# A change to a kernel

A Trainium2 kernel in raw Bass. Each change is traced through the code before it is run; then its result is given, and at the end why.

## The inputs

From the reference program:

~~~python
D_MODEL = 2048
BATCH = 1
SEQ = 256
DEPTH = 2
CTX_LEN = 256
GRID_W = 64
EPS = 1e-6
HEAD_DIM = 128
ATTN_W = 3 * D_MODEL // 4
N_Q_HEADS = ATTN_W // HEAD_DIM
N_KV_HEADS = 4
Q_GROUP = N_Q_HEADS // N_KV_HEADS
KV_W = N_KV_HEADS * HEAD_DIM
ROPE_THETA = 10000.0
Q_BLOCK = 128
POOL_WINDOWS = (2, 4, 8, 16)
POOL_W = D_MODEL // 4
POOL_GROUP = POOL_W // len(POOL_WINDOWS)
EVEN_IN = ATTN_W + 2 * KV_W + POOL_W
EVEN_MIX = ATTN_W + POOL_W
FFT_W = D_MODEL // 2
N_FFT_GROUPS = 4
FFT_GROUP = FFT_W // N_FFT_GROUPS
CONV_W = D_MODEL // 2
CONV_WIDTH = 3
ODD_IN = FFT_W + 3 * CONV_W
ODD_MIX = FFT_W + CONV_W
D_FF = -(-8 * D_MODEL // (3 * 256)) * 256
N_EVEN = (DEPTH + 1) // 2
N_ODD = DEPTH // 2
kernel_name = 'hybrid_attn_pool_fourier_conv_dit'
_drawn_inputs = setup_inputs
def setup_inputs(seed: int = 0) -> dict:
    key = jax.random.key(seed)
    ks = jax.random.split(key, 24)
    nrm = jax.random.normal
    f32 = jnp.float32
    return {
        'x': nrm(ks[0], (BATCH, SEQ, D_MODEL), f32),
        'c': nrm(ks[1], (BATCH, D_MODEL), f32),
        'ctx': nrm(ks[2], (BATCH, CTX_LEN, D_MODEL), f32),
        'c_ctx': nrm(ks[3], (D_MODEL,), f32),
        'norm_g': 1.0 + 0.02 * nrm(ks[4], (DEPTH, 2, D_MODEL), f32),
        'w_mod': nrm(ks[5], (DEPTH, D_MODEL, 6 * D_MODEL), f32) * (0.5 * D_MODEL ** -0.5),
        'b_mod': 0.02 * nrm(ks[6], (DEPTH, 6 * D_MODEL), f32),
        'w_in_even': nrm(ks[7], (N_EVEN, D_MODEL, EVEN_IN), f32) * D_MODEL ** -0.5,
        'w_out_even': nrm(ks[8], (N_EVEN, EVEN_MIX, D_MODEL), f32) * EVEN_MIX ** -0.5,
        'q_norm_g': 1.0 + 0.02 * nrm(ks[9], (N_EVEN, HEAD_DIM), f32),
        'k_norm_g': 1.0 + 0.02 * nrm(ks[10], (N_EVEN, HEAD_DIM), f32),
        'w_pool': nrm(ks[11], (N_EVEN, len(POOL_WINDOWS), POOL_GROUP, POOL_GROUP), f32) * POOL_GROUP ** -0.5,
        'pool_scale': 1.0 + 0.02 * nrm(ks[12], (N_EVEN, POOL_W), f32),
        'w_in_odd': nrm(ks[13], (N_ODD, D_MODEL, ODD_IN), f32) * D_MODEL ** -0.5,
        'w_out_odd': nrm(ks[14], (N_ODD, ODD_MIX, D_MODEL), f32) * ODD_MIX ** -0.5,
        'conv_w': nrm(ks[15], (N_ODD, CONV_WIDTH, CONV_W), f32) * CONV_WIDTH ** -0.5,
        'w_ffn_gate': nrm(ks[16], (DEPTH, D_MODEL, D_FF), f32) * D_MODEL ** -0.5,
        'w_ffn_up': nrm(ks[17], (DEPTH, D_MODEL, D_FF), f32) * D_MODEL ** -0.5,
        'w_ffn_down': nrm(ks[18], (DEPTH, D_FF, D_MODEL), f32) * D_FF ** -0.5,
        'final_g': 1.0 + 0.02 * nrm(ks[19], (D_MODEL,), f32),
    }
def setup_inputs(seed=0):
    import zlib
    import numpy as np
    out = dict(_drawn_inputs(seed))
    spreads = {}
    factors = {'ctx': 3.8,
     'norm_g': 4.27,
     'q_norm_g': 8.0,
     'k_norm_g': 8.0,
     'pool_scale': 8.0,
     'final_g': 2.908}
    for name, (base, spread) in spreads.items():
        noise = np.random.default_rng([zlib.crc32(name.encode()), seed]).standard_normal(out[name].shape)
        drawn = base * np.exp(spread * noise) if base else spread * noise
        out[name] = __import__('jax').numpy.asarray(drawn.astype(out[name].dtype))
    for name, factor in factors.items():
        out[name] = (out[name] * factor).astype(out[name].dtype)
    return out
~~~

## The kernel

This version passes the check below. Parts that the changes do not touch are left out, as marked.

~~~python
from contextlib import ExitStack
from collections import namedtuple
import numpy as np
import concourse.bass as bass
from concourse import mybir
P = 128
D = 2048
KT = D // P
T = 256
NT = T // P
NC = 512
ND = D // NC
DFF = 5632
SLAB_K = 2
RING = 4
N_HEADS, N_KV, HD = 12, 4, 128
# ... lines 17 to 19 left out
START_CHUNKS = 8
MOD_CHUNKS = 6 * D // NC
# ... lines 22 to 30 left out
    def chunk(self, kind, idx, pair, n=8, mods=0, extra=None, both=False):
        c = Chunk(kind, self.w, self.w % RING, self.w // RING, n, self.g, pair, self.uses[pair],
                  tuple(range(self.q, self.q + mods)), idx, extra)
        self.w += n
        self.g += 1
        self.q += mods
        self.uses[pair] += 1
        if both:
            self.uses[1 - pair] += 1
        return c
def moved(c, i, w, g, use, q, idx):
    return c._replace(w0=c.w0 + i * w, round0=c.round0 + i * (w // RING), g=c.g + i * g,
                      use=c.use + i * use, mods=tuple(m + i * q for m in c.mods), idx=c.idx + i * idx)
# ... lines 44 to 53 stand in the diff
        splits = []
        for sp, nch in enumerate(SPLITS):
            mods = 1 if layer == 0 or sp == 0 else 0
# ... lines 57 to 70 left out
def build(nc, x_d, c_d, ctx_d, c_ctx_d, norm_g_d, w_mod_d, b_mod_d, w_in_e_d, w_out_e_d, q_g_d, k_g_d,
# ... lines 72 to 75 left out
    plan, n_slabs = make_plan()
    def slabs(w):
        return w.rearrange("(s j p) (n c) -> n s p j c", p=P, j=SLAB_K, c=NC)
    wv_in_e, wv_out_e = slabs(w_in_e_d[0]), slabs(w_out_e_d[0])
# ... lines 80 to 83 left out
    wv_mod = [slabs(w_mod_d[l]) for l in range(2)]
    even_col = {"q": 0, "k": 3, "v": 4, "u": 5}
    odd_col = {"f": 0, "bg": 2, "cg": 4, "xin": 6}
    with ExitStack() as stack:
        def sb(name, shape, dt=f32):
            return stack.enter_context(nc.sbuf_tensor(name, shape, dt))
        def sem(name):
            return stack.enter_context(nc.semaphore(name))
        x_tok = sb("x_tok", [P, NT, D])
        h_hi, h_lo = sb("h_hi", [P, KT, T], f32r), sb("h_lo", [P, KT, T], f32r)
        m_hi, m_lo = sb("m_hi", [P, KT, T], f32r), sb("m_lo", [P, KT, T], f32r)
        raw = sb("raw", [P, RING, SLAB_K, NC])
        w_hi, w_lo = sb("w_hi", [P, RING, SLAB_K, NC], f32r), sb("w_lo", [P, RING, SLAB_K, NC], f32r)
        mod_raw = sb("mod_raw", [P, RING, SLAB_K, NC])
        acc = sb("acc", [P, 2, NC])
        gate_bc = sb("gate_bc", [P, D])
        scratch = sb("scratch", [P, 6144])
        tables = sb("tables", [P, 2560])
        junk = sb("junk", [P, NC])
        ident, ones = sb("ident", [P, P]), sb("ones", [P, 1])
        rows = sb("rows", [P, 4, P])
        colsA = sb("colsA", [P, P])
        bias_cols = sb("bias_cols", [P, 2 * MOD_CHUNKS, 4])
        mod_cols = sb("mod_cols", [P, 2 * MOD_CHUNKS, 4])
        ctx_cols = sb("ctx_cols", [P, START_CHUNKS, 4])
        silu_c = sb("silu_c", [P, KT, 2])
        s_col = sb("s_col", [P, 2, KT])
# ... lines 111 to 122 left out
        ctx_tok = scratch[:, 0:4096].rearrange("p (t n) -> p t n", t=NT)
# ... lines 124 to 135 left out
        fold = gate_bc[:, 0:1024].rearrange("p (a t d) -> p a t d", a=4, t=NT)
        rope_raw = gate_bc[:, 1024:1536].rearrange("p (a t d) -> p a t d", a=2, t=NT)
        head_g = gate_bc[:, 1536:1792].rearrange("p (a d) -> p a d", a=2)
        pool_mat = tables[:, 0:2048].rearrange("p (g k t) -> p g k t", g=4, k=NT)
        w_pool = tables[:, 2048:2560].rearrange("p (g d) -> p g d", g=4)
# ... lines 141 to 146 left out
        f_sb = scratch[:, 0:2048].rearrange("p (t n) -> p t n", t=NT)
# ... lines 148 to 153 stand in the diff
        def mod_vec(layer, v):
            n = layer * MOD_CHUNKS + v * ND
            return mod_cols[:, n:n + ND, :].rearrange("p n j -> p (n j)")
        bank = [stack.enter_context(nc.psum_tensor(f"bank{i}", [P, NC], f32)) for i in range(8)]
        B_COL, B_A, B_B, B_C = 4, 5, 6, 7
# ... lines 159 to 164 stand in the diff
            sem("start_free"), sem("row_copied"), sem("row_mm"), sem("start_col"))
        pair_freed = [sem("pair0_freed"), sem("pair1_freed")]
        rows_in, x_in, rope_in, tab_in, wpool_in, x_again, fin_in, out_done = (
            sem("rows_in"), sem("x_in"), sem("rope_in"), sem("tab_in"), sem("wpool_in"),
            sem("x_again"), sem("fin_in"), sem("out_done"))
        c_in, c_t = sem("c_in"), sem("c_t")
        ident_ready, cols_t, cols_ready, silu_ready = (
            sem("ident_ready"), sem("cols_t"), sem("cols_ready"), sem("silu_ready"))
        sq_done, rms_ready, norm_x, norm_t, norm_hf, norm_hi, h_ready = (
            sem("sq_done"), sem("rms_ready"), sem("norm_x"), sem("norm_t"), sem("norm_hf"), sem("norm_hi"),
            sem("h_ready"))
# ... lines 176 to 185 left out
        hid_t, hid_hi, hid_lo = sem("hid_t"), sem("hid_hi"), sem("hid_lo")
# ... lines 187 to 196 left out
        HID_CREDIT = 2
# ... lines 198 to 202 left out
        def norm_groups(k):
            if k == 0:
# ... lines 205 to 217 stand in the diff
        def _(sp):
            sp.wait_ge(cols_ready, 4)
            for src, r in ((c_d.rearrange("b (k p) -> (b k) p", p=P), 0),
                           (c_ctx_d.rearrange("(k p) -> k p", p=P), 16)):
                sp.dma_start(rows[r:r + 16, 3, :], src).then_inc(c_in, 16)
            for src, a, r, n in ((norm_g_d.rearrange("l s (k p) -> (l s k) p", p=P), 0, 0, 64),
                                 (conv_w_d.rearrange("o j (k p) -> (o j k) p", p=P), 0, 64, 24),
                                 (pool_scale_d.rearrange("o (k p) -> (o k) p", p=P), 0, 88, 4),
# ... lines 226 to 242 stand in the diff
                    with sp.Fori(0, len(gu)) as i:
                        for c, view in zip(gu[0], (wv_gate, wv_up)):
                            load(moved(c, i, 16, 2, 1, 0, 1), view[layer], first + i)
# ... lines 246 to 252 stand in the diff
                if c.idx == 0:
                    sp.wait_ge(pv_done, 24)
                    sp.dma_start(x_tok[:, :, :], x_d[0].rearrange("(t p) n -> p t n", p=P)) \
                      .then_inc(x_again, 16)
# ... lines 257 to 268 left out
        def _(pool):
            def load_mod(view, n, s, slot):
                pool.dma_start(mod_raw[:, slot, :, :], view[n, s]).then_inc(mod_full[slot], 16)
            pool.memset(ident[:, :], 0.0).then_inc(ident_ready, 1)
            pool.wait_ge(ident_ready, 1)
            pool.affine_select(out=ident[:, :], in_=ident[:, :], compare_op=ALU.not_equal, fill=1.0,
                               base=0, pattern=[[-1, P]], channel_multiplier=1).then_inc(ident_ready, 1)
# ... lines 276 to 289 stand in the diff
                        pool.wait_ge(mod_step, (i + q0) * 16 + 2 * (s - RING + 1))
                        load_mod(wv_mod[layer], i + n0, s, s % RING)
# ... lines 292 to 298 left out
        def _(pe):
            drained = {}
            def take(b, reader, value):
                if b in drained:
                    pe.wait_ge(*drained[b])
                drained[b] = (reader, value)
            pe.wait_ge(ident_ready, 2)
            pe.wait_ge(cols_ready, 4)
            pe.wait_ge(c_in, 32)
            pe.transpose(bank[B_B][:, 0:P], rows[:, 3, :], ident[:, :]).then_inc(c_t, 1)
            pe.wait_ge(rows_in, 16 * 5)
            for a in range(3):
# ... lines 311 to 342 stand in the diff
                    pe.wait_ge(norm_x, n + 1)
                    take(b, norm_hf, n + 1)
                    for j in range(2):
                        for t in range(NT):
                            op = pe.transpose(bank[b][:, j * T + t * P:j * T + (t + 1) * P],
# ... lines 348 to 356 stand in the diff
                for j in range(4):
# ... lines 358 to 363 stand in the diff
                    groups.append((*both, 1 - c.pair))
                for _, _, pair in groups:
                    if not isinstance(c.use, int) or c.use > 0:
                        pe.wait_ge(pair_freed[pair], c.use)
                for s in range(c.n):
# ... lines 369 to 387 stand in the diff
                    mod_columns(prev.mods[-1], acc_slot(prev))
                if s == 4 and c is not None and len(c.mods) == 2:
                    mod_columns(c.mods[0], c.mods[0] % 2)
            def gate_columns(layer, v, n, value):
                take(B_C, gb_in, value)
                g = mod_vec(layer, v)
                if n == 0:
                    pe.wait_ge(mod_col_done, layer * MOD_CHUNKS + (v + 1) * ND - START_CHUNKS)
# ... lines 396 to 400 left out
            def transposes(bk, src, count, sem_):
# ... lines 402 to 408 stand in the diff
                    pe.wait_ge(pt_in, u + 1)
                    take(B_C, mix_lo, u + 1)
# ... lines 411 to 428 left out
            def q_turn(c, t):
# ... lines 430 to 440 stand in the diff
                        take(B_B, kt_in, s + 1)
                        transposes(B_B, lambda j: k_tmp[:, s, j * P:(j + 1) * P], 4, kt_t)
                    if n >= 3 and s in (5, 7):
# ... lines 444 to 452 stand in the diff
                    pe.wait_ge(pair_freed[prev.pair], prev.use + 1)
                    pe.wait_ge(tab_in, 16)
                    pe.wait_ge(pair_freed[0], pool_use[0])
                    for g in range(4):
                        for k in range(NT):
                            op = pe.matmul(bank[g // 2][:, (g % 2) * T:(g % 2 + 1) * T],
# ... lines 459 to 464 stand in the diff
            pe.wait_ge(pair_freed[1], pool_use[1])
# ... lines 466 to 470 left out
            def res_side(c, prev, layer, v, s):
                nonlocal gates_made
                mods_at(c, prev, s)
# ... lines 474 to 480 stand in the diff
                prev = c
# ... lines 482 to 586 left out
        def _(act):
# ... lines 588 to 591 left out
            def hi(c, s):
                slot = (c.slot0 + s) % RING
                if not isinstance(c.w0, int) or c.w0 + s >= RING:
                    act.wait_ge(slab_free, c.w0 + (s - RING + 1))
                act.wait_ge(raw_full[slot], (c.round0 + (c.slot0 + s) // RING + 1) * 16)
                act.activation(w_hi[:, slot, :, :], raw[:, slot, :, :], ACT.Copy).then_inc(hi_done, 1)
            squared = summed = 0
            def square(which, t, n):
                nonlocal squared
                if squared:
                    act.wait_ge(sq_done, squared)
# ... lines 603 to 631 stand in the diff
                    at(s)
# ... lines 633 to 635 left out
            def norm_scaled(k, n, g, which):
                act.wait_ge(rms_ready, which + 1 if k == 0 else k + 2)
                if n >= 2:
                    act.wait_ge(norm_t, n - 1)
                for t in range(NT):
                    op = act.activation(x_norm[:, n % 2, t, :], norm_source(which)[:, t, g * T:(g + 1) * T],
                                        ACT.Copy, scale=rms[:, which, t:t + 1])
                op.then_inc(norm_x, 1)
            def norm_his(k, groups):
                every = norm_groups(k)
                for n, g, which in groups:
                    act.wait_ge(norm_hf, n + 1)
                    act.activation((h_hi, m_hi)[which][:, 2 * g:2 * g + 2, :], hf[:, n % 2, :, :], ACT.Copy) \
                       .then_inc(norm_hi, 1)
                    ahead = n - every[0][0] + 2
                    if ahead < len(every):
                        norm_scaled(k, *every[ahead])
            def norm_start(k):
                for group in norm_groups(k)[:2]:
                    norm_scaled(k, *group)
                norm_his(k, norm_first(k))
# ... lines 657 to 665 left out
            def unit(i):
# ... lines 667 to 682 left out
                if 0 <= i - 7 < 24:
                    u = i - 7
                    act.wait_ge(pv_done, u + 1)
                    h, t = 4 * (u // 8) + u % 4, (u // 4) % 2
# ... lines 687 to 694 stand in the diff
                        for t in range(NT):
                            op = act.activation(k_tmp[:, t, :], bank[t][:, :], ACT.Copy)
# ... lines 697 to 730 left out
                       .then_inc(qt_in, 1)
# ... lines 732 to 741 stand in the diff
                    hi(even_out[0], i - 16)
# ... lines 743 to 780 left out
            def res_phase(chunks, first_at, start):
                prev = None
                for c in chunks:
                    chunk(c, (lambda s: res_at(prev, s)) if prev else first_at, start if prev is None else 0)
                    prev = c
                if "gate" in prev.extra:
                    gate_copy(prev.idx)
                return prev._replace(extra=prev.extra.replace("gate", ""))
# ... lines 789 to 887 left out
        def _(dve):
            steps = 0
            def own(op):
                nonlocal steps
                op.then_inc(v_self, 1)
                steps += 1
            def own_wait():
                dve.wait_ge(v_self, steps)
            def lo(c, s):
                slot = (c.slot0 + s) % RING
# ... lines 898 to 910 stand in the diff
                op = dve.tensor_copy(bias_cols[:, l * MOD_CHUNKS:(l + 1) * MOD_CHUNKS, :].rearrange(
                    "p n j -> p (n j)"), bank[B_A][:, (1 + l) * P:(1 + l) * P + 96])
            op.then_inc(cols_ready, 1)
# ... lines 914 to 928 left out
            def stream_rms(which, sq_count, count):
                dve.wait_ge(sq_done, sq_count)
                ms = msq[:, which, :]
                own(dve.tensor_reduce(ms, sumsq[:, which, :, :], AX.X, ALU.add))
                own_wait()
                own(dve.tensor_scalar(ms, ms, 1.0 / D, EPS, ALU.mult, ALU.add))
# ... lines 935 to 943 stand in the diff
                    for n, g, which in pair:
                        if n >= 2:
                            dve.wait_ge(h_ready, n - 1)
                        dve.wait_ge(norm_t, n + 1)
                        for j in range(2):
                            ft = 2 * g + j
                            op = dve.tensor_scalar(hf[:, n % 2, j, :], bank[B_A + n % 2][:, j * T:(j + 1) * T],
                                                   s_col[:, which, ft:ft + 1], shifts[which][:, ft:ft + 1],
                                                   ALU.mult, ALU.add)
                        op.then_inc(norm_hf, 1)
                    for n, g, which in pair:
                        dve.wait_ge(norm_hi, n + 1)
                        hi_, lo_ = ((h_hi, h_lo), (m_hi, m_lo))[which]
# ... lines 957 to 1003 stand in the diff
                    if k == 0:
# ... lines 1005 to 1011 left out
            def chunk(c, at, start=0):
                total, done = 8 * len(c.mods), 0
# ... lines 1014 to 1025 stand in the diff
            def mod_out(q):
                dve.wait_ge(mod_mm, q + 1)
                dve.tensor_tensor(mod_cols[:, q + START_CHUNKS, :], bank[B_COL][:, 0:4],
                                  bias_cols[:, q + START_CHUNKS, :], ALU.add).then_inc(mod_col_done, 1)
            def mods_at(c, prev, s):
                if s == 4 and prev is not None and prev.mods:
                    mod_out(prev.mods[-1])
                if s == 7 and c is not None and len(c.mods) == 2:
                    mod_out(c.mods[0])
# ... lines 1035 to 1046 stand in the diff
                own_wait()
# ... lines 1048 to 1069 left out
            def unit(i):
# ... lines 1071 to 1085 left out
                if 0 <= i - 4 < 24:
# ... lines 1087 to 1090 left out
                    dve.tensor_scalar(probs[:, b, :], probs[:, b, :], p_inv[:, b:b + 1], None, ALU.mult) \
# ... lines 1092 to 1099 stand in the diff
                        dve.wait_ge(slab_free, prev.w0 + prev.n)
# ... lines 1101 to 1119 left out
                if n >= 3 and s in (4, 6):
# ... lines 1121 to 1124 left out
                    head_norm(q_tmp[:, t, :], t)
# ... lines 1126 to 1140 stand in the diff
                                         in0=bank[2 + g // 2][:, (g % 2) * T:(g % 2 + 1) * T],
                                         scalar=pscale_cols[:, g:g + 1],
                                         in1=m_hi[:, N_HEADS + g, :].bitcast(f32),
                                         op0=ALU.mult, op1=ALU.subtract).then_inc(mix_lo, 1)
# ... lines 1145 to 1162 left out
            def res_phase(chunks, first_at, start):
                prev = None
                for c in chunks:
                    def at(s, prev=prev):
                        if prev is None:
                            first_at(s)
                        else:
                            mods_at(c, prev, s)
                            if s == 3:
                                residual(prev)
                    chunk(c, at, start if prev is None else 0)
                    prev = c
                return prev
            def last_residual(prev, nxt):
                if nxt is not None:
                    prefill(nxt)
                residual(prev)
# ... lines 1180 to 1186 stand in the diff
                    dve.wait_ge(hid_hi, 2 * h + t + 1)
# ... lines 1188 to 1190 left out
                    dve.tensor_tensor(lo_, bank[B_A + t][:, :].rearrange("p (k q) -> p k q", k=4), hi_,
                                      ALU.subtract).then_inc(hid_lo, 1)
# ... lines 1193 to 1349 left out
~~~

## The check

Each version is built for the chip and then run in the instruction-level simulator with its race detector on. The run must end, and the outputs must be finite and agree with the reference within bounds. A version can fail by a data race, a semaphore race, a deadlock, NaN or inf, wrong values, a read of memory that it has not written, or a refusal by the build. The simulator fills memory that was never written with NaN and refuses most reads of bytes that still belong to an earlier tile.

## Change 1, to the kernel above

~~~diff
--- before.py
+++ after.py
@@ -44,10 +44,12 @@
 def make_plan():
     p = Plan()
     plan = {}
-    plan["even_in"] = [p.chunk("k", 0, 0, mods=2, both=True), p.chunk("v", 0, 0, mods=2, both=True),
+    plan["even_in"] = [p.chunk("k", 0, 0, both=True), p.chunk("v", 0, 0, mods=2, both=True),
                        p.chunk("q", 0, 0, mods=2), p.chunk("q", 1, 1, mods=1),
                        p.chunk("q", 2, 0, mods=1), p.chunk("u", 0, 1, mods=1)]
     plan["pool_use"] = (p.pair_use(0), p.uses[1])
+    plan["rest_mods"] = (p.q, p.q + 1)
+    p.q += 2
     plan["even_out"] = [p.chunk("res", n, n % 2, mods=1, extra="stats gate") for n in range(ND)]
     h = 0
     for layer in range(2):
@@ -148,6 +150,9 @@
         y_conv = scratch[:, 0:1024].rearrange("p (c t) -> p c t", c=4)
         odd_tmp = scratch[:, 3072:4096].rearrange("p (t n) -> p t n", t=NT)
         dft1 = scratch[:, 5120:6144].rearrange("p (q n) -> p q n", q=2)
+        start_raw = [mod_raw[:, s, :, :] for s in range(RING)] + \
+            [v[:, i * 1024:(i + 1) * 1024].rearrange("p (j n) -> p j n", j=SLAB_K)
+             for v in (gate_bc, tables) for i in range(2)]
         norm_cols = colsA[:, 0:64]
         conv_cols = colsA[:, 64:88]
         pscale_cols = colsA[:, 88:92]
@@ -159,6 +164,7 @@
         raw_full = [sem(f"raw_full{i}") for i in range(RING)]
         hi_done, lo_done, slab_free = sem("hi_done"), sem("lo_done"), sem("slab_free")
         mod_full = [sem(f"mod_full{i}") for i in range(RING)]
+        start_full = mod_full + [sem(f"start_full{i}") for i in range(RING, 8)]
         mod_step = sem("mod_step")
         mod_mm, mod_col_done = sem("mod_mm"), sem("mod_col_done")
         start_free, row_copied, row_mm, start_col = (
@@ -205,13 +211,15 @@
                 return [(n, n // 2, n % 2) for n in range(16)]
             return [(16 + 8 * (k - 1) + g, g, 0) for g in range(8)]
         def norm_first(k):
-            return norm_groups(k)[:4 if k == 0 else 2]
+            return norm_groups(k)[:2]
+        def start_groups(i):
+            return norm_groups(0)[4 * i:4 * i + 4]
         def norm_side(k, s):
-            if k == 0:
-                return norm_groups(0)[4 + 2 * s:6 + 2 * s]
             return norm_groups(k)[2 + 2 * s:4 + 2 * s]
         def norm_source(which):
             return (x_tok, ctx_tok)[which]
+        def start_col_chunk(m):
+            return m // 2 + ND * (m % 2)
         def acc_slot(c):
             return 0 if c.kind == "gate" else c.mods[-1] % 2
         @block.sync
@@ -226,17 +234,26 @@
                                  (b_mod_d[0].rearrange("(k p) -> k p", p=P), 1, 0, 96),
                                  (b_mod_d[1].rearrange("(k p) -> k p", p=P), 2, 0, 96)):
                 sp.dma_start(rows[r:r + n, a, :], src).then_inc(rows_in, 16)
-            sp.wait_ge(start_free, 4)
-            sp.dma_start(x_tok[:, :, :], x_d[0].rearrange("(t p) n -> p t n", p=P)).then_inc(x_in, 16)
-            sp.wait_ge(start_free, 8)
-            sp.dma_start(ctx_tok, ctx_d[0].rearrange("(t p) n -> p t n", p=P)).then_inc(x_in, 16)
-            sp.wait_ge(start_free, 32)
             def load(c, view, col, row0=0):
                 for s in range(c.n):
-                    if not isinstance(c.w0, int) or c.w0 + s >= RING:
-                        sp.wait_ge(lo_done, c.w0 + (s - RING + 1))
-                    slot = (c.slot0 + s) % RING
-                    sp.dma_start(raw[:, slot, :, :], view[col, row0 + s]).then_inc(raw_full[slot], 16)
+                    load_slab(c, s, view[col, row0 + s])
+            def load_slab(c, s, src):
+                if not isinstance(c.w0, int) or c.w0 + s >= RING:
+                    sp.wait_ge(lo_done, c.w0 + (s - RING + 1))
+                slot = (c.slot0 + s) % RING
+                sp.dma_start(raw[:, slot, :, :], src).then_inc(raw_full[slot], 16)
+            keys = plan["even_in"][0]
+            for m in range(START_CHUNKS):
+                for s in range(RING, 8):
+                    if m > 0:
+                        sp.wait_ge(start_free, 8 * (m - 1) + s + 1)
+                    sp.dma_start(start_raw[s], wv_mod[0][start_col_chunk(m), s]).then_inc(start_full[s], 16)
+                if m == 0:
+                    sp.dma_start(x_tok[:, :, :], x_d[0].rearrange("(t p) n -> p t n", p=P)).then_inc(x_in, 16)
+                    sp.dma_start(ctx_tok, ctx_d[0].rearrange("(t p) n -> p t n", p=P)).then_inc(x_in, 16)
+                else:
+                    load_slab(keys, m - 1, wv_in_e[even_col["k"], m - 1])
+            load_slab(keys, 7, wv_in_e[even_col["k"], 7])
             def ffn(layer):
                 first = 0
                 for gu, down in plan[f"ffn{layer}"]:
@@ -246,7 +263,7 @@
                     for c in down:
                         load(c, wv_down[layer], c.idx, 2 * first)
                     first += len(gu)
-            for c in plan["even_in"]:
+            for c in plan["even_in"][1:]:
                 load(c, wv_in_e, even_col[c.kind] + c.idx)
             for c in plan["even_out"]:
                 load(c, wv_out_e, c.idx)
@@ -276,14 +293,14 @@
             for s in range(RING):
                 load_mod(wv_mod[0], 0, s, s)
             with pool.Fori(0, ND - 1) as i:
-                for s in range(16):
-                    pool.wait_ge(start_free, i * 16 + s + 1)
-                    n, t = [(i, s + 4), (i + 4, s - 4), (i + 1, s - 12)][(s >= 4) + (s >= 12)]
-                    load_mod(wv_mod[0], n, t, s % RING)
-            for s in range(16):
-                pool.wait_ge(start_free, (ND - 1) * 16 + s + 1)
-                n, t = [(ND - 1, s + 4), (START_CHUNKS - 1, s - 4), (START_CHUNKS, s - 12)][(s >= 4) + (s >= 12)]
-                load_mod(wv_mod[0], n, t, s % RING)
+                for b, n in ((0, i + ND), (1, i + 1)):
+                    for s in range(RING):
+                        pool.wait_ge(start_free, i * 16 + (8 * b + s + 1))
+                        load_mod(wv_mod[0], n, s, s)
+            for b, n in ((0, START_CHUNKS - 1), (1, START_CHUNKS)):
+                for s in range(RING):
+                    pool.wait_ge(start_free, (ND - 1) * 16 + 8 * b + s + 1)
+                    load_mod(wv_mod[0], n, s, s)
             def stream(layer, n0, count, q0):
                 with pool.Fori(0, count) as i:
                     for s in range(8):
@@ -311,32 +328,24 @@
                 op = pe.transpose(bank[B_A][:, a * P:(a + 1) * P], rows[:, a, :], ident[:, :])
             op.then_inc(cols_t, 1)
             pe.wait_ge(silu_ready, 2)
-            with pe.Fori(0, ND) as i:
-                def matvec(b, half):
-                    if half == 0:
-                        pe.wait_ge(row_copied, 2 * i + b + 1)
-                    for s in range(4 * half, 4 * half + 4):
-                        pe.wait_ge(mod_full[s % RING], (i * 4 + (2 * b + s // RING + 1)) * 16)
-                        for j in range(SLAB_K):
-                            k = SLAB_K * s + j
-                            op = pe.matmul(bank[b][0:2, :], silu_c[:, k, :], mod_raw[:, s % RING, j, :],
-                                           start=(k == 0), stop=(k == KT - 1))
-                        op.then_inc(start_free, 1)
-                def row_to_cols(b):
-                    pe.wait_ge(row_copied, 2 * i + b + 3)
-                    pe.wait_ge(start_col, 2 * i + b + 1)
-                    for j in range(4):
-                        op = pe.matmul(bank[B_COL][:, 2 * j:2 * j + 2], acc[0:2, b, j * P:(j + 1) * P],
-                                       ident[0:2, 0:2], start=True, stop=True)
-                    op.then_inc(row_mm, 1)
-                matvec(0, 0)
-                matvec(0, 1)
-                matvec(1, 0)
-                row_to_cols(0)
-                matvec(1, 1)
-                row_to_cols(1)
-            drained[B_COL] = (start_col, 2 * ND + 1)
-            drained[B_A] = (cols_ready, 5)
+            def matvec(m):
+                if m > 0:
+                    pe.wait_ge(row_copied, m)
+                for s in range(8):
+                    pe.wait_ge(start_full[s], (m + 1) * 16)
+                    for j in range(SLAB_K):
+                        k = SLAB_K * s + j
+                        op = pe.matmul(bank[B_C][0:2, :], silu_c[:, k, :], start_raw[s][:, j, :],
+                                       start=(k == 0), stop=(k == KT - 1))
+                    op.then_inc(start_free, 1)
+            def row_to_cols(m):
+                pe.wait_ge(row_copied, m + 1)
+                if m > 0:
+                    pe.wait_ge(start_col, m)
+                for j in range(4):
+                    op = pe.matmul(bank[B_COL][:, 2 * j:2 * j + 2], acc[0:2, m % 2, j * P:(j + 1) * P],
+                                   ident[0:2, 0:2], start=True, stop=True)
+                op.then_inc(row_mm, 1)
             def norm_turn(groups):
                 for n, _, _ in groups:
                     b = B_A + n % 2
@@ -348,9 +357,8 @@
                                               x_norm[:, n % 2, t, j * P:(j + 1) * P], ident[:, :])
                     op.then_inc(norm_t, 1)
             def h_waits(k):
-                per = 2 if k == 0 else 1
                 base = norm_groups(k)[0][0]
-                return {s: [(h_ready, base + per * (s + 1))] for s in range(8)}
+                return {s: [(h_ready, base + s + 1)] for s in range(8)}
             def mod_columns(q, slot):
                 take(B_COL, mod_col_done, q + 1)
                 pe.wait_ge(mod_step, (q + 1) * 16)
@@ -358,6 +366,20 @@
                     op = pe.matmul(bank[B_COL][:, j:j + 1], acc[:, slot, j * P:(j + 1) * P], ones[:, :],
                                    start=True, stop=True)
                 op.then_inc(mod_mm, 1)
+            def gemm_slab(c, s, groups):
+                pe.wait_ge(lo_done, c.w0 + s + 1)
+                slot = (c.slot0 + s) % RING
+                for j in range(SLAB_K):
+                    k = SLAB_K * s + j
+                    for a_hi, a_lo, pair in groups:
+                        for t in range(NT):
+                            ps = bank[2 * pair + t][:, :]
+                            ah, al = a_hi[:, k, t * P:(t + 1) * P], a_lo[:, k, t * P:(t + 1) * P]
+                            last = s == c.n - 1 and j == SLAB_K - 1
+                            pe.matmul(ps, ah, w_hi[:, slot, j, :], start=(k == 0), stop=False)
+                            pe.matmul(ps, ah, w_lo[:, slot, j, :], start=False, stop=False)
+                            op = pe.matmul(ps, al, w_hi[:, slot, j, :], start=False, stop=last)
+                op.then_inc(slab_free, 1)
             def gemm(c, hi, lo, side, ready=None, both=None):
                 groups = [(hi, lo, c.pair)]
                 if both:
@@ -369,19 +391,7 @@
                     if ready and s in ready:
                         for w in ready[s]:
                             pe.wait_ge(*w)
-                    pe.wait_ge(lo_done, c.w0 + s + 1)
-                    slot = (c.slot0 + s) % RING
-                    for j in range(SLAB_K):
-                        k = SLAB_K * s + j
-                        for a_hi, a_lo, pair in groups:
-                            for t in range(NT):
-                                ps = bank[2 * pair + t][:, :]
-                                ah, al = a_hi[:, k, t * P:(t + 1) * P], a_lo[:, k, t * P:(t + 1) * P]
-                                last = s == c.n - 1 and j == SLAB_K - 1
-                                pe.matmul(ps, ah, w_hi[:, slot, j, :], start=(k == 0), stop=False)
-                                pe.matmul(ps, ah, w_lo[:, slot, j, :], start=False, stop=False)
-                                op = pe.matmul(ps, al, w_hi[:, slot, j, :], start=False, stop=last)
-                    op.then_inc(slab_free, 1)
+                    gemm_slab(c, s, groups)
                     side(s)
             def mods_at(c, prev, s):
                 if s == 0 and prev is not None and prev.mods:
@@ -402,7 +412,24 @@
                 for j in range(count):
                     op = pe.transpose(bank[bk][:, j * P:(j + 1) * P], src(j), ident[:, :])
                 op.then_inc(sem_, 1)
-            norm_turn(norm_first(0))
+            def key_slab(s):
+                pe.wait_ge(h_ready, 2 * s + 2)
+                gemm_slab(plan["even_in"][0], s, [(h_hi, h_lo, 0), (m_hi, m_lo, 1)])
+            drained[B_A] = (cols_ready, 5)
+            for i in range(ND):
+                matvec(2 * i)
+                if i > 0:
+                    key_slab(2 * i - 2)
+                row_to_cols(2 * i)
+                matvec(2 * i + 1)
+                if i > 0:
+                    key_slab(2 * i - 1)
+                row_to_cols(2 * i + 1)
+                norm_turn(start_groups(i))
+            drained[B_COL] = (start_col, START_CHUNKS)
+            drained[B_C] = (row_copied, START_CHUNKS)
+            for s in range(6, 8):
+                key_slab(s)
             def unit(i):
                 if 0 <= i - 3 < 24:
                     u = i - 3
@@ -430,11 +457,9 @@
                 pe.wait_ge(rope_done, 4 + 2 * c + t + 1)
                 take(B_COL, qt_in, 2 * c + t + 1)
                 transposes(B_COL, lambda j: q_tmp[:, t, j * P:(j + 1) * P], 4, qt_t)
-            prev = None
-            for n, c in enumerate(plan["even_in"]):
+            prev = plan["even_in"][0]
+            for n, c in enumerate(plan["even_in"][1:], 1):
                 def side(s, c=c, n=n, prev=prev):
-                    if n == 0:
-                        norm_turn(norm_side(0, s))
                     mods_at(c, prev, s)
                     if n == 2 and s < 4:
                         pe.wait_ge(rope_done, s + 1)
@@ -444,9 +469,9 @@
                         q_turn(n - 3, (s - 5) // 2)
                     if n >= 4:
                         unit(8 * (n - 4) + s)
-                gemm(c, h_hi, h_lo, side, h_waits(0) if n == 0 else None, both=(m_hi, m_lo) if n < 2 else None)
+                gemm(c, h_hi, h_lo, side, both=(m_hi, m_lo) if n < 2 else None)
                 prev = c
-            pool_use = plan["pool_use"]
+            pool_use, rest = plan["pool_use"], plan["rest_mods"]
             for i in range(16, 28):
                 mods_at(None, prev, i - 16)
                 if i == 24:
@@ -459,6 +484,7 @@
                                            u_sb[:, k, g * P:(g + 1) * P], pool_mat[:, g, k, :],
                                            start=(k == 0), stop=(k == NT - 1))
                     op.then_inc(pool_mm, 1)
+                    mod_columns(rest[0], rest[0] % 2)
                 unit(i)
             pe.wait_ge(pair_freed[0], pool_use[0] + 1)
             pe.wait_ge(wpool_in, 16)
@@ -474,7 +500,7 @@
                 if "gate" in c.extra and s == 4:
                     gate_columns(layer, v, c.idx, gates_made + 1)
                     gates_made += 1
-            prev = None
+            prev = plan["even_out"][0]._replace(mods=rest[1:])
             for c in plan["even_out"]:
                 gemm(c, m_hi, m_lo, lambda s: res_side(c, prev, 0, 2, s),
                      {0: [(mix_lo, EVEN_MIX)]} if c.idx == 0 else None)
@@ -603,29 +629,6 @@
                 squared += 1
                 act.activation(junk[:, :], norm_source(which)[:, t, n * NC:(n + 1) * NC], ACT.Square,
                                accum_out=sumsq[:, which, t, n:n + 1]).then_inc(sq_done, 1)
-            def start_rows(first, end):
-                with act.Fori(first, end) as i:
-                    for b in range(2):
-                        act.wait_ge(start_free, (2 * i + b + 1) * 8)
-                        act.wait_ge(row_mm, 2 * i + b + 1)
-                        act.activation(acc[0:2, b, :], bank[b][0:2, :], ACT.Copy).then_inc(row_copied, 1)
-            start_rows(0, 2)
-            act.wait_ge(x_in, 32)
-            for which in range(2):
-                for t in range(NT):
-                    for n in range(ND):
-                        square(which, t, n)
-            act.dma_start(head_g[:, 0, :], q_g_d[0:1, :].broadcast_to([P, HD])).then_inc(rope_in, 16)
-            act.dma_start(head_g[:, 1, :], k_g_d[0:1, :].broadcast_to([P, HD])).then_inc(rope_in, 16)
-            act.dma_start(rope_raw[:, 0, :, :], rope_cos_d.rearrange("(t p) d -> p t d", p=P)) \
-               .then_inc(rope_in, 16)
-            act.dma_start(rope_raw[:, 1, :, :], rope_sin_d.rearrange("(t p) d -> p t d", p=P)) \
-               .then_inc(rope_in, 16)
-            start_rows(2, ND)
-            for s in range(RING):
-                hi(plan["even_in"][0], s)
-            act.dma_start(pool_mat, pool_mat_d.rearrange("g (k p) t -> p g k t", p=P)).then_inc(tab_in, 16)
-            act.dma_start(w_pool, w_pool_d[0].rearrange("g c d -> c g d")).then_inc(wpool_in, 16)
             def chunk(c, at, start=0):
                 for s in range(start, c.n):
                     hi(c, s)
@@ -687,8 +690,6 @@
                     act.activation(m_hi[:, h, t * P:(t + 1) * P], bank[B_C][:, 0:P], ACT.Copy) \
                        .then_inc(mix_hi, 1)
             def even_at(n, prev, s):
-                if 8 * n + s >= 4:
-                    norm_his(0, norm_side(0, 8 * n + s - 4))
                 if n == 1:
                     if s == 3:
                         act.wait_ge(slab_free, prev.w0 + prev.n)
@@ -732,10 +733,42 @@
                 if n >= 4:
                     unit(8 * (n - 4) + s)
             even_in, even_out = plan["even_in"], plan["even_out"]
-            norm_start(0)
-            prev = None
-            for n, c in enumerate(even_in):
-                chunk(c, lambda s: even_at(n, prev, s), RING if n == 0 else 0)
+            def start_row(m):
+                act.wait_ge(start_free, (m + 1) * 8)
+                if m >= 2:
+                    act.wait_ge(row_mm, m - 1)
+                act.activation(acc[0:2, m % 2, :], bank[B_C][0:2, :], ACT.Copy).then_inc(row_copied, 1)
+            for i in range(ND):
+                start_row(2 * i)
+                if i == 0:
+                    for which in range(2):
+                        act.wait_ge(x_in, 32)
+                        for t in range(NT):
+                            for n in range(ND):
+                                square(which, t, n)
+                else:
+                    hi(even_in[0], 2 * i)
+                start_row(2 * i + 1)
+                if i == 0:
+                    for s in range(2):
+                        hi(even_in[0], s)
+                    for group in norm_groups(0)[:2]:
+                        norm_scaled(0, *group)
+                else:
+                    hi(even_in[0], 2 * i + 1)
+                norm_his(0, start_groups(i))
+            act.wait_ge(start_free, 8 * START_CHUNKS)
+            act.dma_start(head_g[:, 0, :], q_g_d[0:1, :].broadcast_to([P, HD])).then_inc(rope_in, 16)
+            act.dma_start(head_g[:, 1, :], k_g_d[0:1, :].broadcast_to([P, HD])).then_inc(rope_in, 16)
+            act.dma_start(rope_raw[:, 0, :, :], rope_cos_d.rearrange("(t p) d -> p t d", p=P)) \
+               .then_inc(rope_in, 16)
+            act.dma_start(rope_raw[:, 1, :, :], rope_sin_d.rearrange("(t p) d -> p t d", p=P)) \
+               .then_inc(rope_in, 16)
+            act.dma_start(pool_mat, pool_mat_d.rearrange("g (k p) t -> p g k t", p=P)).then_inc(tab_in, 16)
+            act.dma_start(w_pool, w_pool_d[0].rearrange("g c d -> c g d")).then_inc(wpool_in, 16)
+            prev = even_in[0]
+            for n, c in enumerate(even_in[1:], 1):
+                chunk(c, lambda s: even_at(n, prev, s))
                 prev = c
             for i in range(16, 32):
                 if i < 16 + RING:
@@ -898,13 +931,9 @@
                 dve.wait_ge(hi_done, c.w0 + s + 1)
                 dve.tensor_tensor(w_lo[:, slot, :, :], raw[:, slot, :, :], w_hi[:, slot, :, :].bitcast(f32),
                                   ALU.subtract).then_inc(lo_done, 1)
-            dve.memset(ones[:, :], 1.0)
+            dve.memset(ones[:, :], 1.0).then_inc(hid_lo, HID_CREDIT)
             for a in (3, 0, 1, 2):
                 dve.memset(rows[:, a, :], 0.0).then_inc(cols_ready, 1)
-            dve.memset(junk[:, 0:1], 0.0).then_inc(row_copied, 2)
-            dve.memset(junk[:, 1:2], 0.0).then_inc(row_mm, 2)
-            dve.memset(junk[:, 2:3], 0.0).then_inc(start_col, 1)
-            dve.memset(junk[:, 3:4], 0.0).then_inc(hid_lo, HID_CREDIT)
             dve.wait_ge(cols_t, 1)
             dve.tensor_copy(colsA[:, :], bank[B_A][:, 0:P])
             for l in range(2):
@@ -935,9 +964,9 @@
                 own_wait()
                 rsqrt(rms[:, which, :], ms, NT)
                 dve.tensor_copy(junk2[:, :], rms[:, which, :]).then_inc(rms_ready, 1)
-            def scale_col(which, norm_w, scale):
-                own(dve.scalar_tensor_tensor(out=s_col[:, which, :], in0=scale, scalar=1.0, in1=norm_w,
-                                             op0=ALU.add, op1=ALU.mult))
+            def scale_col(which, norm_w, scale, tiles=slice(0, KT)):
+                own(dve.scalar_tensor_tensor(out=s_col[:, which, tiles], in0=scale[:, tiles], scalar=1.0,
+                                             in1=norm_w[:, tiles], op0=ALU.add, op1=ALU.mult))
                 own_wait()
             def norm_step(groups, shifts):
                 for pair in (groups[0:2], groups[2:4]):
@@ -957,47 +986,18 @@
                         dve.tensor_tensor(lo_[:, 2 * g:2 * g + 2, :], hf[:, n % 2, :, :],
                                           hi_[:, 2 * g:2 * g + 2, :].bitcast(f32), ALU.subtract) \
                            .then_inc(h_ready, 1)
-            def start_cols(first, end):
-                with dve.Fori(first, end) as i:
-                    for b in range(2):
-                        dve.wait_ge(row_mm, 2 * i + b + 3)
-                        both = bank[B_COL][:, 0:8].rearrange("p (j v) -> p j v", v=2)
-                        n = i + 4 * b
-                        dve.tensor_tensor(mod_cols[:, n, :], both[:, :, 0], bias_cols[:, n, :], ALU.add)
-                        dve.tensor_tensor(ctx_cols[:, n, :], both[:, :, 1], bias_cols[:, n, :], ALU.add) \
-                           .then_inc(start_col, 1)
-            dve.wait_ge(cols_ready, 5)
-            start_cols(0, 2)
-            for which in range(2):
-                stream_rms(which, 8 * (which + 1), which + 1)
-            dve.wait_ge(rope_in, 64)
-            def halves(ap):
-                return ap.rearrange("p (b h q) -> p b h q", b=2, h=2)
-            for a in range(2):
-                g = head_g[:, a, :]
-                for t in range(NT):
-                    dve.tensor_tensor(fold[:, 2 * a, t, :], rope_raw[:, 0, t, :], g, ALU.mult)
-                    for h in range(2):
-                        op = dve.tensor_tensor(halves(fold[:, 2 * a + 1, t, :])[:, :, h, :],
-                                               halves(rope_raw[:, 1, t, :])[:, :, h, :],
-                                               halves(g)[:, :, 1 - h, :], ALU.mult)
-            own(op)
-            start_cols(2, ND)
-            for s in range(RING):
-                lo(plan["even_in"][0], s)
-            dve.wait_ge(start_col, 2 * ND + 1)
             def norm_w(layer, sub):
                 o = (2 * layer + sub) * KT
                 return norm_cols[:, o:o + KT]
             def mod_slab(q, sl, slot, strict):
-                dve.wait_ge(mod_full[sl % RING], (q * 2 + (2 * START_CHUNKS + sl // RING + 1)) * 16)
+                dve.wait_ge(mod_full[sl % RING], (q * 2 + (START_CHUNKS + sl // RING + 1)) * 16)
                 if sl == 0:
                     if strict:
                         dve.wait_ge(mod_mm, q)
                     elif q >= 2:
                         dve.wait_ge(mod_mm, q - 1)
                     else:
-                        dve.wait_ge(row_mm, 2 * ND + 2)
+                        dve.wait_ge(row_mm, START_CHUNKS)
                 for j in range(SLAB_K):
                     k = SLAB_K * sl + j
                     w = mod_raw[:, sl % RING, j, :]
@@ -1014,12 +1014,12 @@
                 strict = c.kind == "gate" or c is plan["odd_in"][0]
                 for s in range(start, c.n):
                     lo(c, s)
+                    at(s)
                     until = total * (s - start + 1) // (c.n - start)
                     for m in range(done, until):
                         q = c.mods[m // 8]
                         mod_slab(q, m % 8, 0 if c.kind == "gate" else q % 2, strict)
                     done = until
-                    at(s)
             def prefill(c, first=0, end=PRE):
                 for s in range(first, end):
                     lo(c, s)
@@ -1035,12 +1035,45 @@
             even_in, even_out = plan["even_in"], plan["even_out"]
             ctx_scale = ctx_cols[:, ND:2 * ND, :].rearrange("p n j -> p (n j)")
             ctx_shift = ctx_cols[:, 0:ND, :].rearrange("p n j -> p (n j)")
-            scale_col(0, norm_w(0, 0), mod_vec(0, 1))
-            scale_col(1, norm_w(0, 0), ctx_scale)
             start_shifts = (mod_vec(0, 0), ctx_shift)
-            norm_step(norm_first(0), start_shifts)
+            def start_cols(m):
+                n = start_col_chunk(m)
+                both = bank[B_COL][:, 0:8].rearrange("p (j v) -> p j v", v=2)
+                dve.wait_ge(row_mm, m + 1)
+                dve.tensor_tensor(mod_cols[:, n, :], both[:, :, 0], bias_cols[:, n, :], ALU.add)
+                dve.tensor_tensor(ctx_cols[:, n, :], both[:, :, 1], bias_cols[:, n, :], ALU.add) \
+                   .then_inc(start_col, 1)
+            dve.wait_ge(cols_ready, 5)
+            for i in range(ND):
+                start_cols(2 * i)
+                if i == 0:
+                    for which in range(2):
+                        stream_rms(which, 8 * (which + 1), which + 1)
+                else:
+                    lo(even_in[0], 2 * i)
+                start_cols(2 * i + 1)
+                dve.wait_ge(start_col, 2 * i + 2)
+                for which, scale in ((0, mod_vec(0, 1)), (1, ctx_scale)):
+                    scale_col(which, norm_w(0, 0), scale, slice(4 * i, 4 * i + 4))
+                if i == 0:
+                    lo(even_in[0], 0)
+                lo(even_in[0], 2 * i + 1)
+                norm_step(start_groups(i), start_shifts)
+            def halves(ap):
+                return ap.rearrange("p (b h q) -> p b h q", b=2, h=2)
             def heads(ap):
                 return ap.rearrange("p (h d) -> p h d", h=4)
+            def fold_tables():
+                dve.wait_ge(rope_in, 64)
+                for a in range(2):
+                    g = head_g[:, a, :]
+                    for t in range(NT):
+                        dve.tensor_tensor(fold[:, 2 * a, t, :], rope_raw[:, 0, t, :], g, ALU.mult)
+                        for h in range(2):
+                            op = dve.tensor_tensor(halves(fold[:, 2 * a + 1, t, :])[:, :, h, :],
+                                                   halves(rope_raw[:, 1, t, :])[:, :, h, :],
+                                                   halves(g)[:, :, 1 - h, :], ALU.mult)
+                own(op)
             def head_rms(i):
                 own(dve.tensor_scalar(head_ms[:, :, :], head_sq[:, i:i + 2, :], 1.0 / HD, EPS, ALU.mult,
                                       ALU.add))
@@ -1092,8 +1125,8 @@
                        .then_inc(probs_done, 1)
             def even_at(n, prev, s):
                 nonlocal roped
-                if 8 * n + s >= 4:
-                    norm_step(norm_side(0, 8 * n + s - 4), start_shifts)
+                if n == 1 and s == 0:
+                    fold_tables()
                 mods_at(plan["even_in"][n], prev, s)
                 if n == 1:
                     if s == 3:
@@ -1126,15 +1159,19 @@
                     rope(q_tmp[:, t, :], t, 0).then_inc(rope_done, 1)
                 if n >= 4:
                     unit(8 * (n - 4) + s)
-            prev = None
-            for n, c in enumerate(even_in):
-                chunk(c, lambda s: even_at(n, prev, s), RING if n == 0 else 0)
+            prev = even_in[0]
+            for n, c in enumerate(even_in[1:], 1):
+                chunk(c, lambda s: even_at(n, prev, s))
                 prev = c
+            rest = plan["rest_mods"]
             for i in range(16, 32):
                 if i < 16 + RING:
                     lo(even_out[0], i - 16)
                 mods_at(None, prev, i - 16)
                 unit(i)
+                if i == 28:
+                    mod_out(rest[0])
+                mod_slab(rest[(i - 16) // 8], (i - 16) % 8, rest[(i - 16) // 8] % 2, False)
             for g in range(4):
                 dve.wait_ge(mix_hi, 24 + 2 * (g // 2) + 2)
                 dve.scalar_tensor_tensor(out=m_lo[:, N_HEADS + g, :],
@@ -1180,7 +1217,12 @@
                 if nxt is not None:
                     prefill(nxt, PRE, RING)
                 mods_at(None, prev, 4)
-            prev = res_phase(even_out, lambda s: dve.wait_ge(x_again, 16) if s == 7 else None, RING)
+            def first_out(s):
+                if s == 4:
+                    mod_out(rest[1])
+                if s == 7:
+                    dve.wait_ge(x_again, 16)
+            prev = res_phase(even_out, first_out, RING)
             last_residual(prev, plan["ffn0"][0][0][0][0])
             def hid_lo_half(h, i):
                 for t in range(NT):
~~~

### Trace

1. Hunks in order.
- Plan: `k` loses its 2 mods. `rest_mods` takes two queue numbers before `even_out`.
- `start_raw`: 4 slots of `mod_raw`, plus 2 halves of `gate_bc` and columns 0:2048 of `tables`. `start_full` adds 4 semaphores.
- Helpers: `norm_first`, `start_groups`, `start_col_chunk`.
- SP: start slabs 4..7, x, ctx, then the key slabs interleaved.
- Pool: slabs 0..3 of each start chunk.
- PE: unrolled `matvec` (bank 7), `row_to_cols` (bank 4), key GEMM on banks 0..3, `norm_turn` on banks 5/6; `mod_columns(rest[0])` at i=24; `prev` seeded for `even_out`.
- ACT: unrolled rows, squares, `hi`, norms; table DMAs moved after them.
- DVE: credit memsets removed, `scale_col` sliced, `at(s)` moved before the mod slabs, `fold_tables` moved, rest mods in the tail, `first_out`.

2. Queue numbers. Old even_in used 2+2+2+1+1+1=9. New: v (0,1), q (2,3), 4, 5, u 6, rest (7,8); even_out still starts at 9. Parities and later slots are unchanged.

3. Does each start chunk reach its slabs? `start_col_chunk` gives 0,4,1,5,2,6,3,7. Pool trip i=0 loads column 4 after `start_free` 1..4 and column 1 after 9..12. Trip i=2 loads columns 6 and 3. The tail loads column 7 after 49..52 and column 8 after 57..60. SP loads slab s of m after `8*(m-1)+s+1`, the release of the same slot. Each `start_full[s]` has had m+1 loads at chunk m, which `(m + 1) * 16` asks for. Each slot's next DMA is issued only after its previous one was awaited, so one semaphore never counts two in-flight DMAs of a slot; the Trainium skill's DMA page warns that such sharing can release a wait early.

4. `mod_full` afterwards: eight loads for chunks 0..7, and the ninth is column 8 slab 0. `mod_slab(0, 0)` waits `(0+8+0+1)*16`, the ninth; slab 4 waits for the tenth. Pool's stream starts at slab 4 as before.

5. Removed credits. `row_copied`, `row_mm`, `start_col` now start at 0. `matvec(m)` waits `row_copied` m, so bank 7 has been copied. `row_to_cols(m)` waits m+1, and `start_col` m for bank 4. ACT row m waits `row_mm` m-1, so `acc[m%2]` was read by row m-2. DVE `start_cols(m)` waits m+1. Mod slabs 0 and 1 wait `row_mm` 8 before overwriting `acc`. `hid_lo` still gets HID_CREDIT, from the memset of `ones`. The junk memsets had no reader.

6. Deadlock at i=0? SP at m=1 needs `start_free` 8, then issues key slab 0; at m=2 it needs 16, then slab 1. PE runs matvec 0, columns 0, matvec 1, columns 1, with nothing waiting on a key slab. ACT: row 0, 16 squares, row 1, then `hi` 0 and 1. DVE: columns 0, two `stream_rms` (sq_done 8, 16), columns 1, `lo` 0, 1, norms. Nothing closes a cycle.

7. Middle trip i=2. PE matvec 4, then `key_slab(2)`: h_ready 6 and lo_done 3. DVE trip 1 ended at h_ready 8 and lo_done 4. ACT `hi(4)` follows row 4 (start_free 40); SP loads key slab 4 at m=5, after 40 and lo_done 1, and `slab_free` 1 came from `key_slab(0)` in trip 1. `hi(5)` needs start_free 48 and slab_free 2, both past. Last trip: `hi(7)` needs slab_free 4, that is `key_slab(3)` of trip 2, and the final SP load needs lo_done 4. Slabs 6 and 7 follow the last `norm_turn` at h_ready 14 and 16. All eight are loaded, rounded and multiplied once.

8. Norm pipeline. Group n is (n//2, n%2), so slab s needs n=2s+1, h_ready 2s+2: matches. Trip i uses feature tiles 4i..4i+3, shift chunk i and scale chunk 4+i, both made by columns 2i and 2i+1. The DVE page says same-engine RAW needs a semaphore: `dve.wait_ge(start_col, 2 * i + 2)` covers `mod_cols` and `ctx_cols`, and `own_wait` covers `s_col`. `norm_his` issues n+2, so group 4 is in `x_norm` before trip 1; its wait is norm_t 3, satisfied in trip 0. `norm_turn` at n=0 takes bank 5 through cols_ready 5; bank 6 was last used by the c transpose, whose consumer comes before `silu_ready`, awaited by PE.

9. Can a table DMA overwrite slabs still being multiplied? `act.wait_ge(start_free, 8 * START_CHUNKS)` comes before the head, rope, pool matrix and w_pool DMAs. `fold_tables` waits rope_in 64 at v slab 0, so `fold` over `gate_bc` is behind the same point. The first rope is at n=1, s≥3. That suspicion is closed.

10. x and ctx load with no start_free wait now. The old waits also placed them after `silu_ready`. The code that computes silu, and the aliases on scratch, are left out; nothing printed uses `x_tok` or scratch 0:4096 earlier. Placement of `hf` and `x_norm` is left out too, but `gate_bc` and `tables` show other tenants only for later data.

11. `at(s)` before the mod slabs. With two mods, mods[0] completes after s=3; PE needs it at side(4), and DVE's `mod_out` comes at s=7. With one, prev's last mod is complete before the chunk begins, and `mod_out` is at s=4, after PE side(0). A gate chunk's strict wait needs PE's `mod_columns` for the mod before, which PE runs ahead of this chunk. No printed `at` needs the slabs of its own s.

12. Tail. DVE i=16..23 makes q=7 in slot 1, with sl 0 waiting mod_mm 6, from side(0) of u. PE i=16 does q=6, DVE i=20 writes it out. PE i=24 does `mod_columns(7)`, waiting mod_step 128 (DVE i=23) and mod_col_done 7 (i=20). Could DVE need PE i≥24 before finishing i=23? It handles probs u=19 there; PE's score work for that index precedes 24, as far as printed. `pool_mm` is signalled before the new wait. DVE i=28 waits mod_mm 8. q=8 in slot 0 waits mod_mm 7.

13. even_out: PE side(0) runs `mod_columns(8, 0)`, since `acc_slot` of the replaced tuple is 8%2=0, with mod_step 144 after i=31. `first_out` at s=4 writes it out. q=9 uses slot 1 and waits mod_mm 8. Then `mods_at` on the next chunk handles 9 in order. `gate_columns` needs mod_col_done 4 only. Mods 4..11 for the next norm are ready as before.

14. Other k: `h_waits` keeps base+s+1 and `norm_first` gives 2, both as before for k≥1. fp32 operands in `gate_bc`/`tables` are SBUF, as a moving operand must be; `[:, j, :]` is 512 columns, one bank. New storage is aliases only.

15. Weighing. No printed line yields a fault. The riskiest access is the start slabs in `gate_bc` and `tables`, closed by `act.wait_ge(start_free, 8 * START_CHUNKS)`. What remains is the hidden attention pipeline at PE i=24 and hidden scratch aliases. The forecast is that the version passes.

Verdict before the run: it passes the check (chance of passing: 85 in 100).

### Result

The version passed the check.

## Why change 1 passed

A near version failed with a data race:

~~~text
RaceCondition: Single-core race (core 0)
WRITE(junk) without proper synchronization with prior op WRITE(junk) which is DVE instruction #6, but this WRITE is only synchronized with DVE instructions through #5.
Prior Instruction I-13900 : DVE Memset out=[dt.float32@junk_set:[[512, 128], [1, 1]]] mode=Const constant=0  update:S[hid_lo]+=2
Current Instruction I-10930 : ACT Activation wait:S[x_in]>=32 out=[dt.float32@junk_set:[[512, 128], [1, 512]], dt.float32@sumsq_set:[[16, 128], [1, 1]]] in=[dt.float32@x_tok_set:[[4096, 128], [1, 512]], 0, 1, 0] func=ActivationFunctionType.Square  update:S[sq_done]++1
~~~

From that version to this one:

~~~diff
--- before.py
+++ after.py
@@ -932,8 +932,7 @@
                 dve.tensor_tensor(w_lo[:, slot, :, :], raw[:, slot, :, :], w_hi[:, slot, :, :].bitcast(f32),
                                   ALU.subtract).then_inc(lo_done, 1)
-            dve.memset(ones[:, :], 1.0)
+            dve.memset(ones[:, :], 1.0).then_inc(hid_lo, HID_CREDIT)
             for a in (3, 0, 1, 2):
                 dve.memset(rows[:, a, :], 0.0).then_inc(cols_ready, 1)
-            dve.memset(junk[:, 0:1], 0.0).then_inc(hid_lo, HID_CREDIT)
             dve.wait_ge(cols_t, 1)
             dve.tensor_copy(colsA[:, :], bank[B_A][:, 0:P])
~~~

The new order removes a wait that used to shield `junk`. Before, `start_rows(0, 2)` ran ahead of the squares. Its last row waited for `row_mm` 4, two of it credit. The rest needed `row_to_cols(1)` at `start_col` 2, hence one real DVE column step, issued after every junk memset. Now squares follow only `start_row(0)` and the wait for `x_in` 32. The `start_free` 8 of that row leads back through PE's `pe.wait_ge(cols_ready, 4)`, and the x and ctx loads through SP's `sp.wait_ge(cols_ready, 4)`: both reach the last rows memset.

The near version kept `dve.memset(junk[:, 0:1], 0.0).then_inc(hid_lo, HID_CREDIT)` after those memsets. Counting `ones` and four `rows` memsets makes it DVE instruction #6. The message says the ACT Square, writing `junk` as its elementwise output, is ordered only through #5. The deciding rule comes from the message: two writes on different engines need an order even though no printed line reads `junk`.

This version hangs the same credit on `dve.memset(ones[:, :], 1.0)`. The three other junk memsets are gone too, since `row_copied`, `row_mm` and `start_col` start at 0 with rewritten thresholds. As printed, only ACT squares write `junk`, serialized by `act.wait_ge(sq_done, squared)`. `hid_lo` still starts at 2. What a chip would do with the near version is not run.

The trace in hindsight. The forecast was right. Step 5 comes nearest: it sees the credit move to `ones` and says "The junk memsets had no reader", which is true of the printed lines. It does not ask who else writes `junk`; step 6 then counts the 16 squares without naming their output, so the write-write hazard was never tested. Recounts agree: queue numbers 7 and 8 for the rest, the ninth `mod_full` load, `mod_step` 128 and 144. The pass settles, for the simulator, the doubts of step 10 about early x and ctx loads and of step 12 about the pipeline at i=24. Steps 8 (what precedes `silu_ready`), 10 and 12 rested partly on left-out lines.

To carry over. When startup waits are removed or work is moved ahead of them, list every remaining writer of each scratch buffer, including a memset that exists only to carry a semaphore credit and an activation's unused elementwise output, and find the wait that orders writers on different engines.
